# A change to a kernel

A Trainium2 kernel in raw Bass. Each change is traced through the code before it is run; then its result is given, and at the end why.

## The inputs

From the reference program:

~~~python
D_MODEL = 1024
BATCH = 1
SEQ = 512
DEPTH = 1
NSA_HEADS = 8
NSA_KV_GROUPS = 2
NSA_HPG = NSA_HEADS // NSA_KV_GROUPS
NSA_HEAD_DIM = 64
CMP_BLOCK = 32
CMP_STRIDE = 16
CMP_HIDDEN = 256
SLC_BLOCK = 64
SLC_COUNT = 16
WINDOW = 512
Q_BLOCK = 128
ROPE_THETA = 500000.0
ROPE_DIM = NSA_HEAD_DIM // 4
RET_HEADS = 4
RET_HEAD_DIM = 128
RET_CHUNK = 128
RET_ROT_BASE = 10000.0
MLP_HIDDEN = 4 * D_MODEL
NORM_EPS = 1e-6
NEG = -1e30
BIG = 1e30
NSA_Q_W = NSA_HEADS * NSA_HEAD_DIM
NSA_KV_W = NSA_KV_GROUPS * NSA_HEAD_DIM
RET_W = RET_HEADS * RET_HEAD_DIM
IN_SIZES = (NSA_Q_W, NSA_KV_W, NSA_KV_W, NSA_KV_W, NSA_KV_W, NSA_KV_W, NSA_KV_W, 3 * NSA_HEADS,
            RET_W, RET_W, RET_W, RET_W, D_MODEL, D_MODEL)
IN_WIDTH = sum(IN_SIZES)
DEPTH_2 = 2
N_A_LAYERS = DEPTH_2 // 2
N_B_LAYERS = DEPTH_2 - N_A_LAYERS
MLSTM_HEADS = 8
MLSTM_QK_DIM = D_MODEL // 2 // MLSTM_HEADS
MLSTM_V_DIM = D_MODEL // MLSTM_HEADS
MLSTM_CHUNK = 64
MLSTM_IN = sum(MLSTM_SPLITS)
D_FF = 2816
def setup_inputs(seed=0):
    out = dict(first_inputs(seed))
    for name, value in second_inputs(seed + 1).items():
        if name != "x":
            out[name + "_2"] = value
    return out
def setup_inputs(seed=0):
    import zlib
    import numpy as np
    out = dict(_drawn_inputs(seed))
    spreads = {}
    factors = {'cmp_pos_k': 8.0}
    for name, (base, spread) in spreads.items():
        noise = np.random.default_rng([zlib.crc32(name.encode()), seed]).standard_normal(out[name].shape)
        drawn = base * np.exp(spread * noise) if base else spread * noise
        out[name] = __import__('jax').numpy.asarray(drawn.astype(out[name].dtype))
    for name, factor in factors.items():
        out[name] = (out[name] * factor).astype(out[name].dtype)
    return out
~~~

## The kernel

This version passes the check below. Parts that the changes do not touch are left out, as marked.

~~~python
from contextlib import ExitStack
import numpy as np
import concourse.bass as bass
from concourse import mybir
F32, F32R = mybir.dt.float32, mybir.dt.float32r
BF16, I32 = mybir.dt.bfloat16, mybir.dt.int32
ACT = mybir.ActivationFunctionType
ALU = mybir.AluOpType
AX_X = mybir.AxisListType.X
P = 128
S = 512
D = 1024
KT = D // P
TT = S // P
# ... lines 15 to 18 left out
HD, HQ, KV = 64, 8, 2
RH, RD = 4, 128
CB, CS, CH = 32, 16, 256
# ... lines 22 to 26 left out
MH, MK, MV = 8, 64, 128
FH, FD = 16, 64
# ... lines 29 to 40 left out
        self.sem = sem
        self.n = 0
def shape_constants():
# ... lines 44 to 48 left out
    half, rot = 8, 16
# ... lines 50 to 67 left out
    at, off = {}, 0
    for k, v in c.items():
        at[k] = (off, off + v.shape[1])
# ... lines 71 to 87 left out
    f.update(mqk=(4, [(KT, 256)]), mg=(1, [(KT, 128)]), mv=(4, [(4, 512)]), mo=(4, [(4, 512)]), mout=(4, [(4, 512)]))
# ... lines 89 to 96 left out
def packed_weights(inputs):
# ... lines 98 to 107 left out
    def rows(name, a, start, groups):
        half = a.shape[0] // 2
        columns(name, *[a[half * q:half * q + half, start + 512 * g:start + 512 * g + 512] for g in range(groups) for q in range(2)])
    def cat(*parts):
        return np.concatenate(parts, 1)
# ... lines 113 to 119 left out
    for b in range(8):
        c = slice(128 * b, 128 * b + 128)
# ... lines 122 to 135 left out
    for l in range(2):
        up, down = w["ffn_w_up_2"][l], w["ffn_w_down_2"][l]
        for g, (f0, n) in enumerate(FG):
# ... lines 139 to 147 left out
def build(nc, io, at):
    top = ExitStack()
    with top:
        def sb(ctx, name, shape, dt=F32):
            return ctx.enter_context(nc.sbuf_tensor(name, shape, dt))
        def tally(name):
            return Tally(top.enter_context(nc.semaphore(name)))
        raw = [sb(top, f"w_raw{r}", [P, SLOT]) for r in range(2)]
        w_hi = [sb(top, f"w_hi{r}", [P, SLOT], F32R) for r in range(2)]
        w_lo = [sb(top, f"w_lo{r}", [P, SLOT], F32R) for r in range(2)]
        xT = sb(top, "xT", [P, KT, S])
        with ExitStack() as same:
            a_plain = sb(same, "a_plain", [P, KT, S])
        a_hi = sb(top, "a_hi", [P, KT, S], F32R)
        a_lo = sb(top, "a_lo", [P, KT, S], F32R)
        width = io["const"].shape[1]
        const = sb(top, "const_sb", [P, width])
        mean_of = sb(top, "mean_of", [P, 1])
        ident_b = sb(top, "ident_b", [P, P], BF16)
        bias_b = sb(top, "bias_b", [P, P], BF16)
        work4 = sb(top, "work4", [P, 4, S])
# ... lines 169 to 171 left out
        total = sb(top, "total", [P, S])
        inv = sb(top, "inv", [P, S])
        gains = sb(top, "gains", [P, GAINS])
        final_pre = sb(top, "final_pre", [P, KT])
        warm = sb(top, "warm", [P, 1])
        inv_col = sb(top, "inv_col", [P, TT])
        post_col = sb(top, "post_col", [P, TT])
        part_col = sb(top, "part_col", [P, TT])
        conv = sb(top, "conv", [P, 4, 88])
        sizes = (KT * S, KT * S, KT * S, TT * MH * (MV + 1))
        with ExitStack() as same:
            big = [sb(same, f"big{i}", [P, n]) for i, n in enumerate(sizes)]
        big_halves = [sb(top, f"big_halves{i}", [P, n], F32R) for i, n in enumerate(sizes)]
        SHARED = 7424
        with ExitStack() as same:
            parts, sel = sb(same, "fx_parts", [P, S], BF16), sb(same, "fx_sel", [P, FH * P], BF16)
            fx_probs_t = [sb(same, f"fx_probs_t{n}", [P, 3, S]) for n in range(4)]
        with ExitStack() as same:
            sb(same, "shared_probs", [P, 4352])
            fx_first = sb(same, "fx_first", [P, 4, S], F32R)
        with ExitStack() as same:
# ... lines 193 to 199 stand in the diff
        def big_tiles(i, first=0, tiles=KT, dt=F32):
            src = big[i] if dt == F32 else big_halves[i]
            return src[:, first * S:(first + tiles) * S].rearrange("p (k s) -> p k s", s=S)
        bank = [top.enter_context(nc.psum_tensor(f"bank{i}", [P, 512], F32)) for i in range(8)]
        def cst(name):
            return const[:, at[name][0]:at[name][1]]
        ident = cst("ident")
        raw_loaded = [tally(f"raw_loaded{r}") for r in range(2)]
        hi_ready, lo_ready, hi_half_ready = (tally(n) for n in ("hi_ready", "lo_ready", "hi_half_ready"))
# ... lines 209 to 221 left out
        positions_in, high_staged, den_ready = (tally(n) for n in ("positions_in", "high_staged", "den_ready"))
# ... lines 223 to 225 left out
        staged, scores_ready, max_ready, probs_ready = (tally(n) for n in ("staged", "scores_ready", "max_ready", "probs_ready"))
        probs_turned, probs_copied, out_ready, out_done = (tally(n) for n in ("probs_turned", "probs_copied", "out_ready", "out_done"))
# ... lines 228 to 230 left out
        gap_ready, decay_ready, head_gated, weighted = (tally(n) for n in ("gap_ready", "decay_ready", "head_gated", "weighted"))
# ... lines 232 to 241 left out
        led = [products_done, evacuated, rows_done, rows_out, part_ready, part_used, hi_ready, lo_ready, scores_ready,
               max_ready, probs_ready, probs_turned, probs_copied, out_ready, out_done, staged, keys_staged, bias_row_used,
               logits_ready, gap_ready, decay_ready, head_gated, weighted, gelu_ready, tapped, hid_ready,
               squared, summed, mixed, gated, high_staged, den_ready]
        stream = {"slot": 0, "turn": 0}
        spare_w = [big_halves[3][:, n * SLOT:(n + 1) * SLOT] for n in range(2)]
        third_w = [a_lo[:, 4 * n:4 * n + 4, :].rearrange("p k s -> p (k s)") for n in range(2)]
        def ring_of(spec, nxt, b, slot, m):
# ... lines 250 to 253 left out
            turn = 1 if m["eager"] and not m["third"] and isinstance(b, int) and b > spec.blocks else 0
            return [x[(slot + m["turn"] + turn) % 2] for x in (w_hi, w_lo)]
# ... lines 256 to 263 left out
        def loads(eng, spec, nxt, m):
# ... lines 265 to 274 left out
            if nxt is not None:
# ... lines 276 to 281 left out
        def hi_part(act, spec, nxt, b, q, m, half=None):
# ... lines 283 to 289 left out
            if beyond:
                before += 16 * len(range(q, spec.blocks, 2))
                turn = 1
            else:
                turn = b // 2 + 1 if isinstance(b, int) else m["i"] + 2
            act.wait_ge(raw_loaded[slot].sem, before + 16 * turn)
# ... lines 296 to 302 left out
            act.activation(dst[0][:, cols], raw[slot][:, cols], ACT.Copy).then_inc(hi_half_ready.sem if half == 0 else hi_ready.sem, 1)
        def lo_part(dve, spec, nxt, b, q, m, half=None):
# ... lines 305 to 315 left out
            ins = dve.tensor_tensor(dst[1][:, cols], raw[slot][:, cols], dst[0][:, cols].bitcast(F32), ALU.subtract)
            if half != 0:
                ins.then_inc(lo_ready.sem, 1)
# ... lines 319 to 599 left out
        def column_sums(pe, col, src, first, last):
            for t in range(TT):
                ins = pe.matmul(bank[7][:, col + t:col + t + 1], src[:, t * P:(t + 1) * P], mean_of[:, 0:1],
                                start=first and t == 0, stop=last and t == TT - 1)
            return ins
        def spread(pe, dst, col):
            for t in range(TT):
                ins = pe.matmul(dst[:, t * P:(t + 1) * P], col[:, t:t + 1].broadcast_to([P, P]), ident, start=True, stop=True)
            return ins
        def high(act, k, vec, src=xT):
            act.activation(a_hi[:, k, :], src[:, k, :], ACT.Copy, scale=vec(k)).then_inc(split_hi_done.sem, 1)
# ... lines 611 to 628 left out
        def pre_root():
            b_s, b_r, b_i, b_sp = sums_ready.n, root_ready.n, inv_ready.n, spread_ready.n
# ... lines 631 to 650 left out
        def add_and_split(vec, also=None):
            b_sq, b_sum, b_hi, b_lo, b_up, b_ho = squared.n, summed.n, split_hi_done.n, split_lo_done.n, updated.n, half_out.n
            each = 1 if also is None else 2
# ... lines 654 to 665 left out
                dve.wait_ge(halves_done.sem if last else products_done.sem, m["half"] + KT // 4 if last else m["prod"] + b + 1)
# ... lines 667 to 709 left out
        def rows_post(name, y, post, xs, ready, low_bank, add, pre, ahead_act=next_weights, ahead_dve=next_weights,
# ... lines 711 to 725 left out
            b_hi, b_lo, b_xt, b_xc, b_st = split_hi_done.n, split_lo_done.n, x_turned.n, x_copied.n, stored.n
# ... lines 727 to 808 left out
            def square(act, g, t):
# ... lines 810 to 816 left out
                act.activation(as_tiles(unused), source(g, t), ACT.Square,
                               accum_out=y_squares[:, g, t:t + 1]).then_inc(y_squared.sem, 1)
            def post_sqrt(act, t):
# ... lines 820 to 822 left out
                act.activation(post_col[:, t:t + 1], y_squares[:, 1, t:t + 1], ACT.Sqrt, scale=1.0 / D,
                               bias=part_col[:, t:t + 1]).then_inc(post_rooted.sem, 1)
            def pre_sqrt(act, t):
# ... lines 826 to 828 left out
                act.activation(inv_col[:, t:t + 1], x_squares[:, t:t + 1], ACT.Sqrt, scale=1.0 / D, bias=EPS).then_inc(pre_rooted.sem, 1)
            def high_pair(act, pair):
                for i, k in enumerate(order):
# ... lines 832 to 835 left out
                    act.activation(a_hi[:, k, 2 * P * pair:2 * P * (pair + 1)], turn_banks[k // 2][:, cols], ACT.Copy,
                                   scale=pre(k)).then_inc(split_hi_done.sem, 1)
            def keep_pair(act, pair):
                for p in range(4):
                    act.wait_ge(split_lo_done.sem, b_lo + KT * pair + order.index(2 * p + 1) + 1)
                    act.activation(keep[:, 2 * p:2 * p + 2, 2 * P * pair:2 * P * (pair + 1)],
                                   turn_banks[p][:, :].rearrange("p (k s) -> p k s", k=2), ACT.Copy).then_inc(plain_kept.sem, 1)
# ... lines 843 to 885 left out
            def take(dve, g, t):
                if add:
                    y_done(dve, g, t)
                    part = rows_of(y, t, g)
                    dve.tensor_tensor(part, as_tiles((first_banks, second_banks)[g][t]), part, ALU.add).then_inc(y_taken.sem, 1)
# ... lines 891 to 907 left out
            def low_pair(dve, pair):
                for i, k in enumerate(order):
                    dve.wait_ge(split_hi_done.sem, b_hi + KT * pair + i + 1)
                    cols, half = slice((k % 2) * 2 * P, (k % 2 + 1) * 2 * P), slice(2 * P * pair, 2 * P * (pair + 1))
# ... lines 912 to 953 left out
            def store(sp):
# ... lines 955 to 959 left out
                sp.wait_ge(stored.sem, b_st + 16 * 2 * TT)
# ... lines 961 to 991 left out
        def first_tiles():
# ... lines 993 to 1013 left out
            def gpsimd(pool):
                pool.memset(ident_b[:, :], 0.0).then_inc(warm_ready.sem, 1)
# ... lines 1016 to 1020 left out
            def ahead_act(act, second_block):
# ... lines 1022 to 1033 left out
                def high_half(b, half):
                    act.wait_ge(((first_half_in, raw_loaded[0]), (second_half_in, raw_loaded[1]))[b][half].sem, 16)
                    cols = columns_of(SLOT, half)
                    act.activation(w_hi[b][:, cols], raw[b][:, cols], ACT.Copy).then_inc((hi_half_ready, hi_ready)[half].sem, 1)
# ... lines 1038 to 1055 left out
            def ahead_dve(dve, second_block):
# ... lines 1057 to 1061 left out
                def low_half(b, half):
                    dve.wait_ge((hi_half_ready, hi_ready)[half].sem, (0, LEAD)[half] + b + 1)
                    cols = columns_of(SLOT, half)
                    dve.tensor_tensor(w_lo[b][:, cols], raw[b][:, cols], w_hi[b][:, cols].bitcast(F32),
                                      ALU.subtract).then_inc((lo_half_ready, lo_ready)[half].sem, 1)
# ... lines 1067 to 1109 left out
        def scaled_to(dst, scale=1.0):
            def early(dve, b, slot, m):
                dve.wait_ge(products_done.sem, m["prod"] + b + 1)
                for c in range(2):
                    out, src = dst[:, bass.ds(b * 2 + c, 1), :], bank[2 * slot + c][:, None, :]
                    if scale == 1.0:
                        ins = dve.tensor_tensor(out, src, inv[:, None, :], ALU.mult)
                    else:
                        ins = dve.scalar_tensor_tensor(out, src, scale, inv[:, None, :], ALU.mult, ALU.mult)
                ins.then_inc(evacuated.sem, 1)
            return early
        def copy_to(dst):
            def early(dve, b, slot, m):
                dve.wait_ge(products_done.sem, m["prod"] + b + 1)
                for c in range(2):
                    ins = dve.tensor_copy(dst[:, bass.ds(b * 2 + c, 1), :], bank[home(b, slot, m) + c][:, None, :])
                ins.then_inc(evacuated.sem, 1)
            return early
        def add_to(dst):
            def early(dve, b, slot, m):
                dve.wait_ge(products_done.sem, m["prod"] + b + 1)
                for c in range(2):
                    y = dst[:, bass.ds(b * 2 + c, 1), :]
                    ins = dve.tensor_tensor(y, bank[2 * slot + c][:, None, :], y, ALU.add)
                ins.then_inc(evacuated.sem, 1)
            return early
        def scaled_by(dst, scale):
            def early(dve, b, slot, m):
                dve.wait_ge(products_done.sem, m["prod"] + b + 1)
                for c in range(2):
                    ins = dve.tensor_scalar(dst[:, bass.ds(b * 2 + c, 1), :], bank[2 * slot + c][:, None, :], scale, None, ALU.mult)
                ins.then_inc(evacuated.sem, 1)
# ... lines 1142 to 1146 left out
        def rope_tables(work, pos_i, freq, cos, sin):
            ang, turns, rest = work
            a0 = at["angles"][0]
# ... lines 1150 to 1171 left out
            def act_part(act):
# ... lines 1173 to 1176 left out
                act.wait_ge(tables_act.sem, b_a + 1)
                act.activation(sin[:, :], sin[:, :], ACT.Copy, scale=const[:, a0 + freq + 1:a0 + freq + 2]).then_inc(tables_act.sem, 1)
            tables_act.n += 3
            tables_dve.n += 2
            return dve_part, act_part
        def rotate(dve, x, swapped_x, cos, sin):
            like = list(x.shape)
            dve.tensor_tensor(x, x, cos[:, None, :].broadcast_to(like), ALU.mult)
            dve.tensor_tensor(swapped_x, swapped_x, sin[:, None, :].broadcast_to(like), ALU.mult)
# ... lines 1186 to 1193 stand in the diff
            score_bank, turn_bank, out_bank = bank[0:4], bank[4:6], (bank[7], bank[6])
# ... lines 1195 to 1250 stand in the diff
                    out = out_bank[0 if together else p]
                    vals = v_of(n)
                    for j in range(TT):
                        for e in range(2):
                            rows = slice(64 * e, 64 * e + 64)
                            last = pe.matmul(out[rows, j * P:S], vals[:, j, rows], turned_keys(p, e, j),
                                             start=j == 0 and not (together and p == 1),
                                             stop=j == TT - 1 and not (together and p == 0))
                    last.then_inc(out_ready.sem, 1)
# ... lines 1260 to 1270 stand in the diff
                    dve.tensor_tensor(st[1], src, st[0].bitcast(F32), ALU.subtract).then_inc(staged.sem, 1)
            def begin_dve(dve):
                if static:
                    for p in range(2):
                        k = held[p][1]
                        dve.wait_ge(high_staged.sem, b_hi + p + 1)
                        dve.tensor_tensor(k[1], k_of(p), k[0].bitcast(F32), ALU.subtract).then_inc(staged.sem, 1)
# ... lines 1278 to 1305 stand in the diff
                        ends(dve)
                    dve.wait_ge(out_ready.sem, b_o + n + 1)
                    finish(dve, n, out_bank[0 if together else p]).then_inc(out_done.sem, 1)
                def step(s, unit):
                    if unit(0) is not None:
# ... lines 1311 to 1326 stand in the diff
                if static:
                    for p in range(2):
                        act.activation(held[p][1][0], k_of(p), ACT.Copy).then_inc(high_staged.sem, 1)
                stage_high(act, 0)
# ... lines 1331 to 1368 stand in the diff
        def region(off, *shape):
            x = shared[:, off:off + int(np.prod(shape))]
            if len(shape) == 1:
                return x
            names = "abcd"[:len(shape)]
            return x.rearrange(f"p ({' '.join(names)}) -> p {' '.join(names)}", **dict(zip(names[1:], shape[1:])))
        def first_projections(o, vg, gate, tables, first_attention):
            qk, rqk = big_tiles(0), big_tiles(2)
            w1 = [big[1 + s][:, 0:KT * S].rearrange("p (j n) -> p j n", n=CH) for s in range(2)]
# ... lines 1378 to 1382 left out
            probs_t = big[3][:, 3072:4096].rearrange("p (g s) -> p g s", g=KV)
# ... lines 1384 to 1423 left out
            def positions_turned(pe):
                pe.wait_ge(inputs_in[0].sem, b_in[0] + 32)
                for s in range(2):
                    last = pe.transpose(bank[6][:, s * 16:(s + 1) * 16], pe_rows[:, s, :], ident[0:16, 0:16])
# ... lines 1428 to 1433 left out
            def hidden(pe):
                pe.wait_ge(evacuated.sem, e_q + 4)
                pe.wait_ge(pool_step.sem, b_pool + 4)
                lag = 6
                for n in range(CB // 2 + lag):
                    for s, j in ((0, n), (1, n - lag)):
# ... lines 1440 to 1465 left out
            def scores(pe):
                pe.wait_ge(cmp_dve.sem, d0 + 3)
                pe.wait_ge(rotated.sem, b_rot + 2)
                for n in range(4 * TT):
                    for g in range(KV):
                        i, h, half = n // 4, n % 4, slice(64 * g, 64 * g + 64)
# ... lines 1472 to 1487 left out
            def blocks(dve):
                dve.wait_ge(pool_step.sem, b_pool + 4)
                dve.wait_ge(cmp_pe.sem, p0 + 2)
                for s in range(2):
                    for g in range(KV):
                        for h in range(2):
                            half = slice(64 * h, 64 * h + 64)
# ... lines 1495 to 1508 left out
            def softmax(dve):
                bias = cst("cmp_bias").rearrange("p (i c) -> p i c", c=CB)[:, :, None, :].broadcast_to([P, TT, 4, CB])
# ... lines 1511 to 1531 left out
            def probs_copied_dve(dve):
                for g in range(KV):
                    dve.wait_ge(cmp_pe.sem, p0 + 9 + g)
                    dve.tensor_copy(probs_t[:, g, :], bank[5 + g][:, :]).then_inc(cmp_dve.sem, 1)
# ... lines 1536 to 1543 left out
            def hidden_copies(act):
                act.wait_ge(cmp_pe.sem, p0 + 4)
                turned_hid = bank[5][:, 0:2 * P].rearrange("p (t s g c) -> p t s g c", t=2, s=2, c=CB)
                act.activation(hid_k[:, :, :, :], turned_hid[:, :, 0, :, :], ACT.Copy).then_inc(cmp_act.sem, 1)
# ... lines 1548 to 1550 left out
            def exponentials(act):
                for g in range(KV):
                    act.wait_ge(cmp_dve.sem, d0 + 5 + g)
                    act.activation(sc[:, g, :, :, :], sc[:, g, :, :, :], ACT.Exp).then_inc(cmp_act.sem, 1)
# ... lines 1555 to 1623 left out
        def nsa(o, vg, gate, free):
            qk = big_tiles(0)
            space = [big_tiles(1, 4 * r, 4, F32R) for r in range(2)]
            def factor(n, e, i):
                col = 3 * (n // 2) + 12 * e + n % 2 + 1
                return gate[:, i, col:col + 1]
# ... lines 1630 to 1636 left out
        def retention(o, tables, sigs):
# ... lines 1638 to 1647 left out
            def transfers(pool):
                pool.wait_ge(out_ready.sem, b_att)
# ... lines 1650 to 1652 left out
                for n in range(RH):
                    if n >= 2:
                        pool.wait_ge(weighted.sem, b_w0 + TT * (n - 1))
                    pool.dma_start(decay[n % 2], io["decay"][:, n, :]).then_inc(decays_in[n % 2].sem, 16)
            def split_act(act):
                act.wait_ge(out_done.sem, b_done)
                for k in range(4):
                    act.activation(cat_hi[:, k, :], o[:, k, :], ACT.Copy).then_inc(split_hi_done.sem, 1)
# ... lines 1661 to 1678 left out
            b_s, b_w, b_o, b_od = scores_ready.n, weighted.n, out_ready.n, out_done.n
            b_hg, b_r, b_t, b_th, b_to, b_rows, b_a = head_gated.n, root_ready.n, turned.n, turned_hi.n, turned_out.n, rows_out.n, act_step.n
            score_order, score_at = (0, 1, 3, 2), {0: (4, 0), 1: (5, 0), 3: (5, 384), 2: (6, 0)}
            turn_bank = [bank[b] for b in (4, 5, 6, 4)]
# ... lines 1683 to 1685 left out
            def scores(pe, n, tiles):
# ... lines 1687 to 1689 left out
                pe.wait_ge(weighted.sem, b_w + TT * n)
                for j in tiles:
                    pe.matmul(score_tile(j), qk[:, 4 + n, j * P:(j + 1) * P], qk[:, n, j * P:S], start=True, stop=True).then_inc(scores_ready.sem, 1)
            def values(pe, n):
                pe.wait_ge(weighted.sem, b_w + TT * (n + 1))
                pe.wait_ge(out_done.sem, b_od + n)
                for i in range(TT):
                    for j in range(i + 1):
                        last = pe.matmul(bank[7][:, i * P:(i + 1) * P], wts[n % 2][:, j, i * P:(i + 1) * P], vg[:, j, 0, n * P:(n + 1) * P],
                                         start=j == 0, stop=j == i)
                last.then_inc(out_ready.sem, 1)
            def turn(pe, n):
                pe.wait_ge(head_gated.sem, b_hg + n + 1)
                if n == 3:
                    pe.wait_ge(turned_out.sem, b_to + 1)
                for t in range(TT):
                    last = pe.transpose(turn_bank[n][:, t * P:(t + 1) * P], h[n][:, t, :], ident)
                last.then_inc(turned.sem, 1)
            def weigh(dve, n, first, last):
                dve.wait_ge(decays_in[n % 2].sem, 16 * (n // 2 + 1))
                if n >= 2:
                    dve.wait_ge(out_ready.sem, b_o + n - 1)
                for i in range(first, last):
                    j = score_order[i]
                    dve.wait_ge(scores_ready.sem, b_s + TT * n + {1: 3}.get(i, i + 1))
                    dve.scalar_tensor_tensor(wts[n % 2][:, j, j * P:S], score_tile(j), float(RD) ** -0.5, decay[n % 2][:, 0:S - j * P],
                                             ALU.mult, ALU.mult).then_inc(weighted.sem, 1)
# ... lines 1717 to 1728 left out
            def low_turned(dve, n):
                dve.wait_ge(turned_hi.sem, b_th + n + 1)
                dve.tensor_tensor(cat_lo[:, 4 + n, :], turn_bank[n][:, :], cat_hi[:, 4 + n, :].bitcast(F32), ALU.subtract).then_inc(turned_out.sem, 1)
            def take(act, n):
                act.wait_ge(out_ready.sem, b_o + n + 1)
                act.activation(h[n][:, :, :], bank[7][:, :].rearrange("p (t d) -> p t d", d=RD), ACT.Copy)
                for i in range(TT):
                    last = act.activation(total[:, i * P:(i + 1) * P], bank[7][:, i * P:(i + 1) * P], ACT.Square, accum_out=ssq[:, n, i:i + 1])
                last.then_inc(out_done.sem, 1)
            def roots(act, r):
                x = slice(2 * r, 2 * r + 2)
                act.wait_ge(out_done.sem, b_od + 2 * r + 2)
                act.activation(root[:, x, :], ssq[:, x, :], ACT.Sqrt, scale=1.0 / RD, bias=EPS).then_inc(root_ready.sem, 1)
            def high_turned(act, n):
                act.wait_ge(turned.sem, b_t + n + 1)
                act.activation(cat_hi[:, 4 + n, :], turn_bank[n][:, :], ACT.Copy).then_inc(turned_hi.sem, 1)
            b_gate = gated.n
            def gate_early(dve, b, slot, m):
                dve.wait_ge(products_done.sem, m["prod"] + b + 1)
                for c in range(2):
                    ins = dve.tensor_tensor(sigs[b][:, c, :], bank[2 * slot + c][:, :], inv[:, :], ALU.mult)
                ins.then_inc(evacuated.sem, 1)
# ... lines 1751 to 1989 left out
        def mlstm(ctx, b_sum, ready, rows, spare):
# ... lines 1991 to 2076 left out
            b_t, b_th, b_to = turned.n, turned_hi.n, turned_out.n
# ... lines 2078 to 2085 left out
            def turn_bank(n):
# ... lines 2087 to 2098 left out
            def scores(pe, c, part):
# ... lines 2100 to 2105 left out
                for e, j in (score_order[0:2], score_order[2:6], score_order[6:8])[part]:
                    half = slice(64 * e, 64 * e + 64)
                    pe.matmul(score_tile(e, j), qk[half, 4 + c, j * P:(j + 1) * P], qk[half, c, j * P:S],
                              start=True, stop=True).then_inc(scores_ready.sem, 1)
            def values(pe, n):
                pe.wait_ge(weighted.sem, b_w + PER * (n // 2) + PER - 1 + n % 2)
                pe.wait_ge(out_done.sem, b_od + n)
                for i in range(TT):
                    for j in range(i + 1):
                        last = pe.matmul(outs[i // 2][:, i % 2, :], wts[n % 2][j][:, i * P:(i + 1) * P], v[:, j, n, :],
                                         start=j == 0, stop=j == i)
                last.then_inc(out_ready.sem, 1)
# ... lines 2118 to 2131 left out
            def turn(pe, n):
                pe.wait_ge(head_gated.sem, b_hg + n + 1)
                if n % 2:
                    pe.wait_ge(weighted.sem, b_w + PER * PAIRS)
                if n >= 2:
                    pe.wait_ge(turned_out.sem, b_to + n - 1)
                for t in range(TT):
                    last = pe.transpose(turn_bank(n)[:, t * P:(t + 1) * P], h[n][:, t, :], ident)
                last.then_inc(turned.sem, 1)
# ... lines 2141 to 2171 left out
            def gap(dve, n):
                c, e = n // 2, n % 2
                dve.wait_ge(bias_row_in[e].sem, b_row[e] + 16 * (c + 1))
                if c > 0:
                    dve.wait_ge(weighted.sem, b_w + PER * c - 1 + e)
# ... lines 2177 to 2180 left out
            def weigh(dve, c, first, last):
                for i in range(first, last):
                    e, j = score_order[i]
                    dve.wait_ge(scores_ready.sem, b_s + PER * c + {2: 5, 3: 6}.get(i, i + 1))
                    dve.wait_ge(decay_ready.sem, b_x + 2 * c + e + 1)
                    if c > 0:
                        dve.wait_ge(out_ready.sem, b_o + 2 * (c - 1) + e + 1)
                    dve.scalar_tensor_tensor(wts[e][j][:, j * P:S], score_tile(e, j), float(MK) ** -0.5, dec[e][:, j, 0:S - j * P],
                                             ALU.mult, ALU.mult).then_inc(weighted.sem, 1)
            def denominators(dve, n):
                dve.wait_ge(out_ready.sem, b_o + n + 1)
# ... lines 2192 to 2296 left out
            def take(act, n):
                act.wait_ge(den_ready.sem, b_n + n + 1)
                for b in range(2):
                    act.activation(h[n][:, 2 * b:2 * b + 2, :], outs[b][:, :, 0:MV], ACT.Copy)
                for i in range(TT):
                    last = act.activation(total[:, i * MV:(i + 1) * MV], outs[i // 2][:, i % 2, 0:MV], ACT.Square, accum_out=ssq[:, n, i:i + 1])
                last.then_inc(out_done.sem, 1)
            def gates_out(act, u):
# ... lines 2305 to 2309 left out
                act.activation(og_all[:, 4 * g:4 * g + 4, t, :], bank[t % 2][:, :].rearrange("p (h d) -> p h d", d=MV), ACT.Tanh,
                               scale=half_col[:, t:t + 1]).then_inc(rows_out.sem, 1)
            def roots(act, r):
                x = batches[r]
                act.wait_ge(root_ready.sem, b_r + 2 * r + 1)
                act.activation(root[:, x, :], root[:, x, :], ACT.Sqrt, scale=1.0 / P, bias=EPS).then_inc(root_ready.sem, 1)
            def high_turned(act, n):
                act.wait_ge(turned.sem, b_t + n + 1)
                act.activation(x_hi[:, n, :], turn_bank(n)[:, :], ACT.Copy, scale=gain(12, n)).then_inc(turned_hi.sem, 1)
# ... lines 2319 to 2382 left out
            return stages + last, begin, lambda pool: pool.wait_ge(out_ready.sem, b_o + MH)
        def ffn(l, begin, y, u, z, free):
# ... lines 2385 to 2393 left out
                for g, (f0, n) in enumerate(FG):
# ... lines 2395 to 2398 left out
                    def first_tap(act, b, slot, m, tap=tap):
                        act.wait_ge(first_out.sem, m["first"] + b + 1)
                        act.wait_ge(hid_ready.sem, m["hid"] + 2 * b - 2)
                        act.activation(z[slot][:, 0, :], u[slot][:, 0, 2:S + 2], ACT.Identity, scale=tap(2, b, 0),
                                       bias=tap(3, b, 0)).then_inc(tapped.sem, 1)
# ... lines 2404 to 2406 left out
                    def late_act(act, b, slot, m, tap=tap, first_tap=first_tap):
# ... lines 2408 to 2410 left out
                        act.activation(z[slot][:, 1, :], u[slot][:, 1, 2:S + 2], ACT.Identity, scale=tap(2, b, 1),
                                       bias=tap(3, b, 1)).then_inc(tapped.sem, 1)
# ... lines 2413 to 2415 left out
                        act.activation(h_hi[:, bass.ds(b, 1), :], z[slot][:, 0:1, :], ACT.Copy).then_inc(part_ready.sem, 1)
                    def early_dve(dve, b, slot, m):
                        dve.wait_ge(tapped.sem, m["tap"] + 2 * b - 2)
                        if second(slot, m):
                            dve.wait_ge(halves_done.sem, m["half"] + ((b + 1) // 2 if isinstance(b, int) else m["i"] + 1))
# ... lines 2421 to 2460 left out
        def fox(y, begin, small):
                gT = y
                with ExitStack() as inner:
                    kT, qT = big_tiles(1), big_tiles(2)
                    v = big[3][:, 0:TT * FH * FD].rearrange("p (t n) -> p t n", t=TT)
                    with ExitStack() as tmp:
                        bias = sb(tmp, "fx_bias", [FH, 1])
# ... lines 2468 to 2470 left out
                        def bias_load(sp):
                            sp.dma_start(bias[:, :], io["kv_b_f_2"].rearrange("(h a) -> h a", a=1)).then_inc(inputs_in[0].sem, 16)
# ... lines 2473 to 2482 left out
                        def clear(pool):
                            pool.wait_ge(hid_ready.sem, b_hid)
                            pool.memset(parts[:, :], 0.0).then_inc(pool_step.sem, 1)
                            pool.memset(sel[:, :], 0.0).then_inc(pool_step.sem, 1)
                        def gate_bias(dve, b, slot, m):
# ... lines 2488 to 2490 left out
                            dve.tensor_scalar(lf[:, :], lf[:, :], bias[:, 0:1], None, ALU.add)
                            dve.drain()
                            sig_begin(dve)
                        def gate_sums(dve, b, slot, m):
# ... lines 2495 to 2501 left out
                            else:
                                rows = slice(32 * (b - 1), 32 * (b - 1) + FH)
                                dve.tensor_copy(parts[rows, :], t1[:, :])
                                dve.drain()
                                if b < 3:
                                    dve.tensor_copy(t2[:, :], parts[rows, :])
# ... lines 2508 to 2510 left out
                        def gate_logs(act, b, slot, m):
# ... lines 2512 to 2514 left out
                            else:
                                rows = slice(32 * (b - 1), 32 * (b - 1) + FH)
                                act.activation(sel[rows, :].rearrange("p (h q) -> p h q", q=P),
                                               ident[0:FH, 0:FH, None].broadcast_to([FH, FH, P]), ACT.Copy)
# ... lines 2519 to 2524 left out
                        def gates_act(act, b, slot, m):
                            act.wait_ge(products_done.sem, m["prod"] + b + 1)
                            for c in range(2):
                                ins = act.activation(gT[:, b * 2 + c, :], bank[2 * slot + c][:, :], ACT.Sigmoid)
                            ins.then_inc(evacuated.sem, 1)
                        stage, ready = split_gained(lambda k: gain(4, k), y)
                        stages.append(stage)
                        stages.append(dense("fg", two_chunks(a_tiles), none, none, none, gates_act, tile_ready=ready))
                def space(n):
                    if n == 0:
                        return [[fx_first[:, r + h, :] for h in range(2)] for r in (0, 2)]
                    return [[x[:, r + n % 2, :] for x in (a_hi, a_lo)] for r in (0, 2)]
                def finish(dve, n, out):
                    return dve.tensor_tensor(gT[:, n, :], out[:, :], gT[:, n, :], ALU.mult)
# ... lines 2539 to 2545 stand in the diff
                        act.wait_ge(out_done.sem, b_done + k + 1)
                        act.activation(a_hi[:, k, :], gT[:, k, :], ACT.Copy).then_inc(split_hi_done.sem, 1)
                def split_low(dve, tiles):
                    for k in tiles:
                        dve.wait_ge(split_hi_done.sem, b_hi + k + 1)
                        dve.tensor_tensor(a_lo[:, k, :], gT[:, k, :], a_hi[:, k, :].bitcast(F32), ALU.subtract).then_inc(split_lo_done.sem, 1)
                attend, begin_act, begin_dve = attention(
                    FH // 4, lambda n: qT[:, n, :], lambda n: kT[:, n, :], lambda n: v[:, :, n * P:(n + 1) * P], False, space, None, finish, False,
                    fx_probs_t, sq + y_part + [a_plain[:, r, :] for r in (4, 5)], (evacuated.n + 4, rows_out.n, cmp_dve.n), key_bias,
# ... lines 2555 to 2562 left out
                b_out = out_ready.n
                return stages + more, begin, lambda pool: pool.wait_ge(out_ready.sem, b_out)
# ... lines 2565 to 2592 left out
def kernel(**inputs):
# ... lines 2594 to 2596 left out
    packed, at, decay = shape_constants()
# ... lines 2598 to 2616 left out
    build(nc, io, at)
    r = _run(nc, [arrays], core_ids=[0])
    return np.ascontiguousarray(np.asarray(r.results[0]["out_x"]))[None]
~~~

## The check

Each version is built for the chip and then run in the instruction-level simulator with its race detector on. The run must end, and the outputs must be finite and agree with the reference within bounds. A version can fail by a data race, a semaphore race, a deadlock, NaN or inf, wrong values, a read of memory that it has not written, or a refusal by the build. The simulator fills memory that was never written with NaN and refuses most reads of bytes that still belong to an earlier tile.

## Change 1, to the kernel above

~~~diff
--- before.py
+++ after.py
@@ -193,7 +193,7 @@
             sb(same, "shared_front", [P, 4096])
             pos_i = sb(same, "pos_i", [P, S], I32)
         shared = sb(top, "shared", [P, SHARED])
-        neg_max, row_sum = ([sb(top, f"{n}{r}", [P, 2]) for r in range(3)] for n in ("neg_max", "row_sum"))
+        neg_max, row_sum = ([sb(top, f"{n}{r}", [P, 4]) for r in range(3)] for n in ("neg_max", "row_sum"))
         ret_ssq, ret_root = (sb(top, n, [P, RH, TT]) for n in ("ret_ssq", "ret_root"))
         one = sb(top, "one", [P, 1])
         y_squares, x_squares = sb(top, "y_squares", [P, 2, TT]), sb(top, "x_squares", [P, TT])
@@ -1186,8 +1186,9 @@
             dve.drain()
             return dve.tensor_tensor(x, x, swapped_x, ALU.add)
         def attention(turns_n, q_of, k_of, v_of, static, space, factor, finish, together, lent, probs, free, key_bias=None, ends=None):
-            U, pairs = TT, 2 * turns_n
-            units = U * pairs
+            GROUPS = (((0, 0), (1, P)), ((2, 0),), ((3, 0),))
+            G, LAG, pairs = len(GROUPS), 3, 2 * turns_n
+            groups = G * pairs
             probs_t = [lent[0:2], lent[2:4]]
             def turned_keys(p, e, j):
                 return probs_t[p][e][:, j, j * P:S] if j < 3 else probs_t[p][e][:, 1, 0:P]
@@ -1195,56 +1196,65 @@
             b_st, b_s, b_m, b_p, b_hi = staged.n, scores_ready.n, max_ready.n, probs_ready.n, high_staged.n
             b_n, b_t, b_c, b_o, b_d = weighted.n, probs_turned.n, probs_copied.n, out_ready.n, out_done.n
             b_e, b_ro, b_cd = free
+            heads = [slice(64 * e, 64 * e + 64) for e in range(2)]
+            held = [space(n) for n in range(pairs)]
             once = 2 if static else 0
             each = 1 if static else 2
-            held = [space(n) for n in range(pairs)]
+            def staged_for(n):
+                return once + each * (n + 1)
             def stagings(n):
                 q, k = held[n]
                 return [(q, q_of(n))] + ([] if static else [(k, k_of(n))])
+            def members(u):
+                return [(i, (i + 1) * P, at) for i, at in GROUPS[u % G]]
+            def parts_until(u):
+                return 2 * (TT * (u // G) + sum(len(x) for x in GROUPS[:u % G]))
             def prob(u, e):
                 return probs[2 * (u % 3) + e]
-            def column(x, u, e):
-                return x[u % 3][:, e:e + 1]
+            def column(x, u, r, e):
+                return x[u % 3][:, 2 * r + e:2 * r + e + 1]
             def steps(lag, step):
-                for s in range(units + lag):
-                    step(s, lambda lead: s - lead if 0 <= s - lead < units else None)
+                for s in range(groups + lag):
+                    step(s, lambda lead: s - lead if 0 <= s - lead < groups else None)
             def last_of(u):
-                return u is not None and u % U == U - 1
+                return u is not None and u % G == G - 1
             def tensor(pe):
                 def score(u):
-                    n, i = u // U, u % U
-                    w = (i + 1) * P
+                    n = u // G
                     q, k = held[n]
-                    half = [slice(64 * e, 64 * e + 64) for e in range(2)]
                     out = [score_bank[2 * (u % 2) + e] for e in range(2)]
                     if u < 2:
                         pe.wait_ge(evacuated.sem, b_e - 1 + u)
-                    if i == 0:
-                        pe.wait_ge(staged.sem, b_st + once + each * (n + 1))
+                    if u % G == 0:
+                        pe.wait_ge(staged.sem, b_st + staged_for(n))
                     if u >= 2:
-                        pe.wait_ge(probs_ready.sem, b_p + 2 * (u - 1))
+                        pe.wait_ge(probs_ready.sem, b_p + parts_until(u - 1))
                     for a, b in ((0, 0), (0, 1), (1, 0)):
+                        for i, w, at in members(u):
+                            for e in range(2):
+                                pe.matmul(out[e][:, at:at + w], q[a][heads[e], i * P:(i + 1) * P], k[b][heads[e], 0:w],
+                                          start=a == 0 and b == 0 and at == 0, stop=False)
+                    if key_bias is not None:
+                        for i, w, at in members(u):
+                            key_bias(pe, [x[:, at:at + w] for x in out], n, w)
+                    for i, w, at in members(u):
                         for e in range(2):
-                            pe.matmul(out[e][:, 0:w], q[a][half[e], i * P:w], k[b][half[e], 0:w],
-                                      start=a == 0 and b == 0, stop=False)
-                    if key_bias is not None:
-                        key_bias(pe, out, n, w)
-                    for e in range(2):
-                        last = pe.matmul(out[e][:, i * P:w], ident_b[:, :], bias_b[:, :], start=False, stop=True)
+                            last = pe.matmul(out[e][:, at + i * P:at + w], ident_b[:, :], bias_b[:, :], start=False, stop=(i, at) == GROUPS[u % G][-1])
                     last.then_inc(scores_ready.sem, 1)
                 def turn(u):
                     if u == 0:
                         pe.wait_ge(rows_out.sem, b_ro)
                         pe.wait_ge(cmp_dve.sem, b_cd)
+                    pe.wait_ge(weighted.sem, b_n + parts_until(u + 1))
                     for e in range(2):
-                        pe.wait_ge(weighted.sem, b_n + 2 * u + e + 1)
                         if u >= 1:
                             pe.wait_ge(probs_copied.sem, b_c + 2 * u + e - 1)
-                        for j in range(u % U + 1):
-                            last = pe.transpose(turn_bank[e][:, j * P:(j + 1) * P], prob(u, e)[:, j * P:(j + 1) * P], ident)
+                        for i, w, at in members(u):
+                            for j in range(at, at + w, P):
+                                last = pe.transpose(turn_bank[e][:, j:j + P], prob(u, e)[:, j:j + P], ident)
                         last.then_inc(probs_turned.sem, 1)
                 def values(u):
-                    n, p = u // U, u // U % 2
+                    n, p = u // G, u // G % 2
                     pe.wait_ge(probs_copied.sem, b_c + 2 * u + 2)
                     if n >= 2:
                         pe.wait_ge(out_done.sem, b_d + (n // 2 if together else n - 1))
@@ -1260,11 +1270,11 @@
                 def step(s, unit):
                     if unit(0) is not None:
                         score(unit(0))
-                    if unit(3) is not None:
-                        turn(unit(3))
-                    if last_of(unit(4)):
-                        values(unit(4))
-                steps(5, step)
+                    if unit(LAG) is not None:
+                        turn(unit(LAG))
+                    if last_of(unit(LAG + 1)):
+                        values(unit(LAG + 1))
+                steps(LAG + 2, step)
             def stage_low(dve, n):
                 for r, (st, src) in enumerate(stagings(n)):
                     dve.wait_ge(high_staged.sem, b_hi + once + n * each + r + 1)
@@ -1278,28 +1288,29 @@
                 stage_low(dve, 0)
             def vector(dve):
                 def maximum(u):
-                    w = (u % U + 1) * P
                     dve.wait_ge(scores_ready.sem, b_s + u + 1)
+                    if u >= 3:
+                        dve.wait_ge(probs_ready.sem, b_p + parts_until(u - 2))
                     for e in range(2):
-                        if u >= 3:
-                            dve.wait_ge(probs_ready.sem, b_p + 2 * u + e - 5)
-                        dve.tensor_reduce(column(neg_max, u, e), score_bank[2 * (u % 2) + e][:, 0:w], AX_X, ALU.max,
-                                          negate=True).then_inc(max_ready.sem, 1)
+                        for r, (i, w, at) in enumerate(members(u)):
+                            last = dve.tensor_reduce(column(neg_max, u, r, e), score_bank[2 * (u % 2) + e][:, at:at + w], AX_X, ALU.max,
+                                                     negate=True)
+                        last.then_inc(max_ready.sem, 1)
                 def weigh(u):
-                    n, i = u // U, u % U
-                    w = (i + 1) * P
-                    dve.wait_ge(probs_ready.sem, b_p + 2 * u + 2)
-                    dve.reciprocal(row_sum[u % 3][:, :], row_sum[u % 3][:, :])
+                    n, count = u // G, 2 * len(members(u))
+                    dve.wait_ge(probs_ready.sem, b_p + parts_until(u + 1))
+                    dve.reciprocal(row_sum[u % 3][:, 0:count], row_sum[u % 3][:, 0:count])
                     dve.drain()
-                    for e in range(2):
-                        x, scale = prob(u, e)[:, 0:w], column(row_sum, u, e)
-                        if factor is None:
-                            ins = dve.tensor_scalar(x, x, scale, None, ALU.mult)
-                        else:
-                            ins = dve.tensor_scalar(x, x, scale, factor(n, e, i), ALU.mult, ALU.mult)
-                        ins.then_inc(weighted.sem, 1)
+                    for r, (i, w, at) in enumerate(members(u)):
+                        for e in range(2):
+                            x, scale = prob(u, e)[:, at:at + w], column(row_sum, u, r, e)
+                            if factor is None:
+                                ins = dve.tensor_scalar(x, x, scale, None, ALU.mult)
+                            else:
+                                ins = dve.tensor_scalar(x, x, scale, factor(n, e, i), ALU.mult, ALU.mult)
+                            ins.then_inc(weighted.sem, 1)
                 def take(u):
-                    n, p = u // U, u // U % 2
+                    n, p = u // G, u // G % 2
                     if together and p == 0:
                         return
                     if ends is not None and n == pairs - 1:
@@ -1311,16 +1322,16 @@
                         maximum(unit(0))
                     if unit(1) is not None:
                         weigh(unit(1))
-                    if last_of(unit(6)):
-                        take(unit(6))
-                    if s % U == 0 and unit(0) is not None and s // U + 1 < pairs:
-                        stage_low(dve, s // U + 1)
-                steps(7, step)
+                    if last_of(unit(LAG + 2)):
+                        take(unit(LAG + 2))
+                    if s % G == 0 and unit(0) is not None and s // G + 1 < pairs:
+                        stage_low(dve, s // G + 1)
+                steps(LAG + 3, step)
             def stage_high(act, n):
                 if n == 1:
                     act.wait_ge(evacuated.sem, b_e)
                 elif n >= 2:
-                    act.wait_ge(scores_ready.sem, b_s + U * (n - 1))
+                    act.wait_ge(scores_ready.sem, b_s + G * (n - 1))
                 for st, src in stagings(n):
                     act.activation(st[0], src, ACT.Copy).then_inc(high_staged.sem, 1)
             def begin_act(act):
@@ -1331,38 +1342,41 @@
                 act.activation(warm[:, :], one[:, :], ACT.Exp)
             def scalar(act):
                 def exponential(u):
-                    w = (u % U + 1) * P
+                    if u >= 3:
+                        act.wait_ge(probs_turned.sem, b_t + 2 * u - 4)
                     for e in range(2):
                         act.wait_ge(max_ready.sem, b_m + 2 * u + e + 1)
-                        if u >= 3:
-                            act.wait_ge(probs_turned.sem, b_t + 2 * u + e - 5)
-                        act.activation(prob(u, e)[:, 0:w], score_bank[2 * (u % 2) + e][:, 0:w], ACT.Exp,
-                                       bias=column(neg_max, u, e), accum_out=column(row_sum, u, e)).then_inc(probs_ready.sem, 1)
+                        for r, (i, w, at) in enumerate(members(u)):
+                            act.activation(prob(u, e)[:, at:at + w], score_bank[2 * (u % 2) + e][:, at:at + w], ACT.Exp,
+                                           bias=column(neg_max, u, r, e), accum_out=column(row_sum, u, r, e)).then_inc(probs_ready.sem, 1)
                 def copy(u):
-                    n, p, i = u // U, u // U % 2, u % U
+                    n, p = u // G, u // G % 2
+                    if n >= 2:
+                        act.wait_ge(out_ready.sem, b_o + n - 1)
                     for e in range(2):
                         act.wait_ge(probs_turned.sem, b_t + 2 * u + e + 1)
-                        if n >= 2:
-                            act.wait_ge(out_ready.sem, b_o + n - 1)
-                        if i == 3:
-                            act.activation(turned_keys(p, e, 3), turn_bank[e][:, 3 * P:4 * P], ACT.Copy)
-                        m = min(i + 1, 3)
-                        act.activation(probs_t[p][e][:, 0:m, i * P:(i + 1) * P],
-                                       turn_bank[e][:, 0:m * P].rearrange("p (j t) -> p j t", t=P),
-                                       ACT.Copy).then_inc(probs_copied.sem, 1)
+                        for i, w, at in members(u):
+                            if i == 3:
+                                act.activation(turned_keys(p, e, 3), turn_bank[e][:, 3 * P:4 * P], ACT.Copy)
+                            m = min(i + 1, 3)
+                            last = act.activation(probs_t[p][e][:, 0:m, i * P:(i + 1) * P],
+                                                  turn_bank[e][:, at:at + m * P].rearrange("p (j t) -> p j t", t=P), ACT.Copy)
+                        last.then_inc(probs_copied.sem, 1)
                 def step(s, unit):
-                    if s % U == 0 and unit(0) is not None and s // U + 1 < pairs:
-                        stage_high(act, s // U + 1)
-                    if unit(3) is not None:
-                        copy(unit(3))
+                    if s % G == 0 and unit(0) is not None and s // G + 1 < pairs:
+                        stage_high(act, s // G + 1)
+                    if unit(LAG) is not None:
+                        copy(unit(LAG))
                     if unit(0) is not None:
                         exponential(unit(0))
-                steps(4, step)
-            staged.n += once + pairs * each
-            high_staged.n += once + pairs * each
-            scores_ready.n += units
-            for t in (max_ready, probs_ready, weighted, probs_turned, probs_copied):
-                t.n += 2 * units
+                steps(LAG + 1, step)
+            staged.n += staged_for(pairs - 1)
+            high_staged.n += staged_for(pairs - 1)
+            scores_ready.n += groups
+            for t in (probs_ready, weighted):
+                t.n += 2 * TT * pairs
+            for t in (max_ready, probs_turned, probs_copied):
+                t.n += 2 * groups
             out_ready.n += pairs
             out_done.n += turns_n if together else pairs
             return {"tensor": tensor, "vector": vector, "scalar": scalar}, begin_act, begin_dve
@@ -2539,7 +2553,7 @@
                 def key_bias(pe, out, n, w):
                     for e in range(2):
                         head = (2 * n + e) * P
-                        pe.matmul(out[e][:, 0:w], sel[:, head:head + P], parts[:, 0:w], start=False, stop=False)
+                        pe.matmul(out[e], sel[:, head:head + P], parts[:, 0:w], start=False, stop=False)
                 b_hi, b_lo, b_done = split_hi_done.n, split_lo_done.n, out_done.n
                 def split_high(act):
                     for k in range(KT):
~~~

### Trace

1. The diff, hunk by hunk.
 - `neg_max`, `row_sum`: six tiles grow from `[P, 2]` to `[P, 4]`, 48 bytes per partition in all.
 - `attention` header: four units per head pair become three groups. Group 0 holds query tile 0 at column 0 and tile 1 at column 128; groups 1 and 2 hold tiles 2 and 3.
 - `score`, `turn`, `values`: banks 0-3, 4-5, 7/6; semaphores `probs_ready`, `weighted`, `probs_copied`, `scores_ready`, `probs_turned`.
 - `maximum`, `weigh`, `take`: columns `2 * r + e`, one `max_ready` per head, one `weighted` per part.
 - `exponential`, `copy`, `stage_high`: `probs_ready` per part, `probs_copied` per head and group.
 - Tallies at the end; `key_bias` now takes already sliced outputs.

2. Shapes. `members(0)` gives (0,128,0) and (1,256,128), so scores fill columns 0-383 of a 512-column bank, 1536 of 2048 bytes. `members(1)` is (2,384,0) and `members(2)` is (3,512,0). `parts_until` for u = 0..6 yields 0, 4, 6, 8, 12, 14, 16. The loop name `at` hides the outer dictionary `at` only inside functions that never call `cst`.

3. Can two tiles in one bank spoil the accumulation? In group 0 the first matmul has `start=a == 0 and b == 0 and at == 0` true for tile 0 and false for tile 1. The Trainium skill's PSUM page says a starting matmul clears the bits of the whole bank over the quadrants written, and that a later one without the flag overwrites where a bit is clear. Tile 0 starts once, before tile 1's (0,0) product. Columns 128-383 are therefore overwritten first and then added to; columns 0-127 keep their bits. Passes (0,1), (1,0), the key bias and the mask all have `start=False`. No second start lands in that bank before the reads. Tile 0's chain never gets `stop`, but the skill gives `last_mm` no observable effect on hardware, so on a chip its sum is complete all the same.

4. Mask and key-bias columns. The mask writes `at + i * P:at + w`: 0-127 for tile 0, 256-383 for tile 1, the diagonal block in each case. `key_bias` gets `x[:, at:at + w]` with `parts[:, 0:w]`: widths 128 and 256 match. It has both outputs before either is masked. Operands keep their dtypes, and outputs remain F32 PSUM within one bank.

5. Are score banks reused too soon? At u = 2 the wait is `parts_until(1)` = 4, and `exponential(0)` makes exactly four increments (two heads, two tiles). At u = 3 it is 6, reached after group 1. At u = 4 it is 8, reached after group 2. The exponentials follow the maxima on the same bank, so both readers have finished.
 On the read side, `last.then_inc(max_ready.sem, 1)` fires after both reduces of head e, so the ACT read of that bank starts after the DVE read. The reduce of head 1 uses the neighbouring bank, which is no collision.

6. Small columns. For group 0 the columns are r=0: 0,1 and r=1: 2,3. `reciprocal` covers `0:count` = 4, or 2 for the single-tile groups, all written by `accum_out`; no unwritten column is touched. A `drain` stands before the scaling reads the reciprocal. Rewriting `neg_max[u % 3]` at u = 3 waits for `parts_until(1)` = 4, the end of exponential 0. Rewriting `row_sum` and `prob` at u = 3 waits for `probs_turned` 2*3-4 = 2, both heads of group 0 turned, which itself followed `weighted` 4.

7. Turning and copying. `turn(0)` waits `weighted` ≥ 4, `turn(1)` ≥ 6, `turn(2)` ≥ 8: complete groups. Before writing bank e it waits `probs_copied` ≥ 2u+e-1; at u = 1 that is 1 and 2, the copies of group 0. Tile 1 transposes prob columns 128-383 into the same columns of the turn bank. `copy` reads `turn_bank[e][:, at:at + m * P]`, that is 128-383 with m = 2, into key slots 0 and 1 at queries 128-255.
 Tile 0 fills slot 0, queries 0-127; tile 3's extra block goes to slot 1, queries 0-127, which no other tile writes. `values` reads only causal blocks, all written by then. ACT is strict FIFO by the skill, so the increment on the last copy covers the earlier one.

8. Could the wider early writes hit lent memory still in use? Group 0 now fills 384 columns of its prob tiles where 128 were filled, group 1 384 for 256, group 2 512 for 384, all before `turn(0)` takes its `rows_out` and `cmp_dve` waits. `exponential(0)` waits on `max_ready`, whose reduce is queued behind earlier DVE work, and that reduce waits on `scores_ready`, queued behind earlier PE matmuls; matmuls complete in program order. ACT is FIFO. Earlier compute on PE and DVE is therefore behind the write, and so is ACT's own up to its staging copies, for which DVE waits in `stage_low`. A DMA or Pool user of the lent tiles would lie in omitted lines.

9. Deadlock. Step s on PE is score(s), turn(s-3), values(s-4); on ACT copy(s-3), exponential(s); on DVE max(s), weigh(s-1), take(s-5).
 - score(s) needs exponential(s-2), an earlier ACT step.
 - turn(s-3) needs weigh(s-3), DVE step s-2, and copy(s-4), ACT step s-1.
 - exponential(s) needs turn(s-3), placed after score(s), which needs nothing from ACT step s.
 - values(s-4) needs copy(s-4), ACT step s-1.
 - Copy of pair n ≥ 2 begins at ACT step 3n+3 and waits on values of n-2, PE step 3n.
 - values of n runs at PE step 3n+6 and needs take of n-2, DVE step 3n+1; in the `together` form n = 2 at step 12 needs the take at step 10.
 No cycle appears, and the last steps, LAG+2, LAG+3 and LAG+1 past the end, empty every lag.

10. Staging. At ACT step 3(n-1), `stage_high(n)` waits for `G * (n - 1)` scores, all pairs through n-2; that frees the alternating staging space. PE issues the last of those at step 3n-4. `stage_low(n)` follows at DVE step 3n-3, and score(3n) waits `staged_for(n)`: for `each` = 2, `once` = 0 and n = 1, that is 4, the count after two pairs. With `static` it is 2+1+1 = 4 as well, counting the two held keys.

11. Tallies. `probs_ready` and `weighted` gain 2*4*pairs = 8 per pair, and the increments are 4+2+2 = 8. `max_ready`, `probs_turned` and `probs_copied` gain 6 per pair, matching two per group; `scores_ready` gains 3. Later phases such as `b_s, b_w` in retention start from these tallies.

12. Weighing. No fault is found in the printed lines. The riskiest access is tile 1's unflagged first matmul at column 128, closed by `at == 0` in the start flag together with tile 0 going first. Residual risk lies in omitted users of lent tiles and the unseen space total, which grows by at most 48 bytes. The forecast is that the version passes.

Verdict before the run: it passes the check (chance of passing: 88 in 100).

### Result

The version passed the check.

## Why change 1 passed

A near version failed with a data race:

~~~text
PsumBankConflict: PSUM bank conflict (core 0): Activation READ(bank0) and the earlier DVE READ(bank0) both use PSUM bank 0, partitions 0-31, and nothing orders them: the earlier instruction is DVE instruction #134 and engine Activation is only synchronized with DVE instructions through #132.
Prior Instruction I-3381 : DVE TensorReduce out=[dt.float32@neg_max0_set+2:[[4, 128], [1, 1]]] in=[dt.float32@bank0_set+128:[[512, 128], [1, 256]]] op=AluOpType.max axis=AxisListType.X negate=True  update:S[max_ready]++1
[cut]
~~~

From that version to this one (the hunks that bear on the fault; 2 others are left out):

~~~diff
--- before.py
+++ after.py
@@ -1292,8 +1292,9 @@
                     if u >= 3:
                         dve.wait_ge(probs_ready.sem, b_p + parts_until(u - 2))
-                    for r, (i, w, at) in enumerate(members(u)):
-                        for e in range(2):
-                            dve.tensor_reduce(column(neg_max, u, r, e), score_bank[2 * (u % 2) + e][:, at:at + w], AX_X, ALU.max,
-                                              negate=True).then_inc(max_ready.sem, 1)
+                    for e in range(2):
+                        for r, (i, w, at) in enumerate(members(u)):
+                            last = dve.tensor_reduce(column(neg_max, u, r, e), score_bank[2 * (u % 2) + e][:, at:at + w], AX_X, ALU.max,
+                                                     negate=True)
+                        last.then_inc(max_ready.sem, 1)
                 def weigh(u):
                     n, count = u // G, 2 * len(members(u))
@@ -1344,7 +1345,7 @@
                     if u >= 3:
                         act.wait_ge(probs_turned.sem, b_t + 2 * u - 4)
-                    for r, (i, w, at) in enumerate(members(u)):
-                        for e in range(2):
-                            act.wait_ge(max_ready.sem, b_m + parts_until(u, 2 * r + e + 1))
+                    for e in range(2):
+                        act.wait_ge(max_ready.sem, b_m + 2 * u + e + 1)
+                        for r, (i, w, at) in enumerate(members(u)):
                             act.activation(prob(u, e)[:, at:at + w], score_bank[2 * (u % 2) + e][:, at:at + w], ACT.Exp,
                                            bias=column(neg_max, u, r, e), accum_out=column(row_sum, u, r, e)).then_inc(probs_ready.sem, 1)
~~~

The easiest break is a bank read by two engines at once. Group 0 puts query tiles 0 and 1 of one head in one bank, so DVE reads it with two reduces and ACT then reads it with two exponentials. In `attention`, the passing version raises `max_ready` only through `last.then_inc(max_ready.sem, 1)`, after both reduces of head e. ACT waits for `b_m + 2 * u + e + 1` before its first read of that bank. The other head lies in the neighbouring bank.

The near version looped r outside e and incremented after every reduce. Its DVE order was (r0, e0), (r0, e1), (r1, e0). ACT's first wait was met by the first of these, so it could read `bank0` while the third was still reading it. The message names that third one: `neg_max0_set+2`, `bank0_set+128`, 256 columns. DVE #134 is two instructions after #132, the last one ACT was synchronized with. Disjoint columns do not help.

The deciding rule stands in the message and in the Trainium skill's PSUM page, which agree: two engines must not touch one bank and quadrant at once, read against read included. Before the change each head had a single reduce per bank and unit, with its own increment, so ACT's wait covered it.

On a chip. No chip run of this version is shown, and a pass in the simulator leaves that open.

The trace in hindsight. The forecast was right. Step 5 decided it: "fires after both reduces of head e, so the ACT read of that bank starts after the DVE read". That is exactly the order the near version lacked. Step 12 puts the greatest risk on tile 1's unflagged matmul, whereas the near run met the shared-bank read that step 5 closes in one sentence. Step 8 rested on left-out lines for DMA or Pool users of the lent tiles; the pass settles that doubt for the simulator, as it does the unseen space total of step 12.

To carry over. When a change packs two tiles of work into one PSUM bank, check that the signal to the second engine follows the first engine's last read of that bank, not its first, or that the first engine waits for the second before it reads that bank again, even where both only read and the columns are disjoint.
